# Seventh mixed row block in the feed-forward down-projection, with the SBUF tiles around it reassigned

A Trainium2 kernel in Tile, reviewed for correctness before it was run.

## The reference

~~~python
import jax, jax.numpy as jnp
from jax import lax
import numpy as np
D_MODEL = 1024
BATCH = 1
SEQ = 256
DEPTH = 2
A_HEADS = 8
A_HEAD_DIM = 64
A_PATTERNS = ((128, 1), (512, 4), (2048, 16))
A_WIDTH = A_HEADS * A_HEAD_DIM
B_GROUPS = 4
B_GROUP_DIM = 128
B_CHUNK = 128
B_WIDTH = B_GROUPS * B_GROUP_DIM
C_HEADS = 16
C_HEAD_DIM = 64
C_WIDTH = C_HEADS * C_HEAD_DIM
C_BLOCK = 256
C_TOPK = 3
C_QCHUNK = 32
D_FF = 2816
EPS = 1e-6
AB_IN_WIDTH = 3 * A_WIDTH + 2 * B_WIDTH
AB_MIX_WIDTH = A_WIDTH + B_WIDTH
N_EVEN = (DEPTH + 1) // 2
N_ODD = DEPTH // 2
kernel_name = 'hybrid_dilated_gmlp_moba_macaron'
def rms_norm(x, g):
    xf = x.astype(jnp.float32)
    y = xf * lax.rsqrt(jnp.mean(xf * xf, axis=-1, keepdims=True) + EPS)
    return (y * g.astype(jnp.float32)).astype(x.dtype)
def swiglu(x, w_gate, w_up, w_down):
    return (jax.nn.silu(x @ w_gate) * (x @ w_up)) @ w_down
def to_heads(t, n_heads, head_dim):
    b, s, _ = t.shape
    return t.reshape(b, s, n_heads, head_dim).transpose(0, 2, 1, 3)
def from_heads(t):
    b, h, s, hd = t.shape
    return t.transpose(0, 2, 1, 3).reshape(b, s, h * hd)
def dilated_window_attention(q, k, v, window, dilation):
    b, h, s, hd = q.shape
    w = window // dilation
    span = w * dilation
    sp = -(-s // span) * span
    nb = sp // span
    def to_sub(t):
        t = jnp.pad(t, ((0, 0), (0, 0), (0, sp - s), (0, 0)))
        t = t.reshape(b, h, sp // dilation, dilation, hd)
        t = jnp.swapaxes(t, 2, 3)
        return t.reshape(b, h, dilation, nb, w, hd)
    def with_prev(t):
        prev = jnp.pad(t[:, :, :, :-1], ((0, 0), (0, 0), (0, 0), (1, 0), (0, 0), (0, 0)))
        return jnp.concatenate([prev, t], axis=-2)
    qb = to_sub(q)
    kk = with_prev(to_sub(k))
    vv = with_prev(to_sub(v))
    scores = jnp.einsum('bhrnqd,bhrnkd->bhrnqk', qb, kk).astype(jnp.float32) * (hd ** -0.5)
    qi = jnp.arange(w)[:, None]
    kj = jnp.arange(2 * w)[None, :] - w
    dist = qi - kj
    band = (dist >= 0) & (dist <= w)
    has_prev = (jnp.arange(nb)[:, None, None] > 0) | (kj >= 0)[None]
    mask = band[None] & has_prev
    scores = jnp.where(mask, scores, -jnp.inf)
    m = jnp.max(scores, axis=-1, keepdims=True)
    p = jnp.exp(scores - m)
    l = jnp.sum(p, axis=-1, keepdims=True)
    out = jnp.einsum('bhrnqk,bhrnkd->bhrnqd', (p / l).astype(v.dtype), vv)
    lse = (m + jnp.log(l))[..., 0]
    def from_sub(t):
        rest = t.shape[5:]
        t = t.reshape((b, h, dilation, sp // dilation) + rest)
        t = jnp.swapaxes(t, 2, 3).reshape((b, h, sp) + rest)
        return t[:, :, :s]
    return from_sub(out), from_sub(lse)
def mixture_of_dilations(q, k, v):
    outs, lses = [], []
    for window, dilation in A_PATTERNS:
        o, lse = dilated_window_attention(q, k, v, window, dilation)
        outs.append(o.astype(jnp.float32))
        lses.append(lse)
    wts = jax.nn.softmax(jnp.stack(lses, axis=0), axis=0)
    return jnp.sum(wts[..., None] * jnp.stack(outs, axis=0), axis=0).astype(q.dtype)
def chunked_spatial_gating(u, v, v_norm_g, w_s, b_s):
    b, s, g, c = u.shape
    u = jax.nn.gelu(u)
    v = rms_norm(jax.nn.gelu(v), v_norm_g)
    sp = -(-s // B_CHUNK) * B_CHUNK
    v = jnp.pad(v, ((0, 0), (0, sp - s), (0, 0), (0, 0))).reshape(b, sp // B_CHUNK, B_CHUNK, g, c)
    causal = jnp.tril(jnp.ones((B_CHUNK, B_CHUNK), dtype=bool))
    ws = jnp.where(causal[None], w_s, jnp.zeros_like(w_s))
    mixed = jnp.einsum('gpq,bnqgc->bnpgc', ws, v) + jnp.swapaxes(b_s, 0, 1)[None, None, :, :, None]
    mixed = mixed.reshape(b, sp, g, c)[:, :s]
    return (u * mixed).reshape(b, s, g * c)
def ab_mixer(x, w_in, v_norm, w_s, b_s, w_out):
    z = x @ w_in
    qa, ka, va, ub, vb = jnp.split(
        z, [A_WIDTH, 2 * A_WIDTH, 3 * A_WIDTH, 3 * A_WIDTH + B_WIDTH], axis=-1)
    b, s, _ = x.shape
    a_out = mixture_of_dilations(to_heads(qa, A_HEADS, A_HEAD_DIM),
                                 to_heads(ka, A_HEADS, A_HEAD_DIM),
                                 to_heads(va, A_HEADS, A_HEAD_DIM))
    a_out = from_heads(a_out)
    b_out = chunked_spatial_gating(ub.reshape(b, s, B_GROUPS, B_GROUP_DIM),
                                   vb.reshape(b, s, B_GROUPS, B_GROUP_DIM),
                                   v_norm, w_s, b_s)
    return jnp.concatenate([a_out, b_out], axis=-1) @ w_out
def moba_attention(q, k, v):
    b, h, s, hd = q.shape
    sp = -(-s // C_BLOCK) * C_BLOCK
    pad = ((0, 0), (0, 0), (0, sp - s), (0, 0))
    q, k, v = jnp.pad(q, pad), jnp.pad(k, pad), jnp.pad(v, pad)
    nb = sp // C_BLOCK
    topk = min(C_TOPK, nb)
    kb = k.reshape(b, h, nb, C_BLOCK, hd)
    vb = v.reshape(b, h, nb, C_BLOCK, hd)
    k_mean = jnp.mean(kb.astype(jnp.float32), axis=3).astype(k.dtype)
    scale = hd ** -0.5
    n_chunks = sp // C_QCHUNK
    qc = jnp.moveaxis(q.reshape(b, h, n_chunks, C_QCHUNK, hd), 2, 0)
    bi = jnp.arange(b)[:, None, None, None]
    hi = jnp.arange(h)[None, :, None, None]
    block_ids = jnp.arange(nb)
    def one_chunk(args):
        c, qq = args
        start = c * C_QCHUNK
        own = start // C_BLOCK
        qpos = start + jnp.arange(C_QCHUNK)
        gate = jnp.einsum('bhqd,bhnd->bhqn', qq, k_mean).astype(jnp.float32)
        gate = jnp.where(block_ids < own, gate, -jnp.inf)
        _, idx = lax.top_k(gate, topk)
        valid = idx < own
        k_sel = kb[bi, hi, idx]
        v_sel = vb[bi, hi, idx]
        s_sel = jnp.einsum('bhqd,bhqtkd->bhqtk', qq, k_sel).astype(jnp.float32) * scale
        s_sel = jnp.where(valid[..., None], s_sel, -jnp.inf).reshape(b, h, C_QCHUNK, topk * C_BLOCK)
        k_own = lax.dynamic_index_in_dim(kb, own, axis=2, keepdims=False)
        v_own = lax.dynamic_index_in_dim(vb, own, axis=2, keepdims=False)
        s_own = jnp.einsum('bhqd,bhkd->bhqk', qq, k_own).astype(jnp.float32) * scale
        kpos = own * C_BLOCK + jnp.arange(C_BLOCK)
        s_own = jnp.where(kpos[None, :] <= qpos[:, None], s_own, -jnp.inf)
        p = jax.nn.softmax(jnp.concatenate([s_sel, s_own], axis=-1), axis=-1).astype(v.dtype)
        p_sel = p[..., :topk * C_BLOCK].reshape(b, h, C_QCHUNK, topk, C_BLOCK)
        p_own = p[..., topk * C_BLOCK:]
        return (jnp.einsum('bhqtk,bhqtkd->bhqd', p_sel, v_sel)
                + jnp.einsum('bhqk,bhkd->bhqd', p_own, v_own))
    out = lax.map(one_chunk, (jnp.arange(n_chunks), qc))
    out = jnp.moveaxis(out, 0, 2).reshape(b, h, sp, hd)
    return out[:, :, :s]
def c_mixer(x, w_in, w_out):
    q, k, v = jnp.split(x @ w_in, 3, axis=-1)
    o = moba_attention(to_heads(q, C_HEADS, C_HEAD_DIM),
                       to_heads(k, C_HEADS, C_HEAD_DIM),
                       to_heads(v, C_HEADS, C_HEAD_DIM))
    return from_heads(o) @ w_out
def setup_inputs(seed: int = 0) -> dict:
    key = jax.random.key(seed)
    ks = jax.random.split(key, 18)
    f32 = jnp.float32
    def nrm(k, shape, scale):
        return jax.random.normal(k, shape, f32) * scale
    def gain(k, shape):
        return 1.0 + 0.02 * jax.random.normal(k, shape, f32)
    return {
        'x': nrm(ks[0], (BATCH, SEQ, D_MODEL), 1.0),
        'ffn1_norm': gain(ks[1], (DEPTH, D_MODEL)),
        'ffn1_w_gate': nrm(ks[2], (DEPTH, D_MODEL, D_FF), D_MODEL ** -0.5),
        'ffn1_w_up': nrm(ks[3], (DEPTH, D_MODEL, D_FF), D_MODEL ** -0.5),
        'ffn1_w_down': nrm(ks[4], (DEPTH, D_FF, D_MODEL), D_FF ** -0.5),
        'mix_norm': gain(ks[5], (DEPTH, D_MODEL)),
        'ffn2_norm': gain(ks[6], (DEPTH, D_MODEL)),
        'ffn2_w_gate': nrm(ks[7], (DEPTH, D_MODEL, D_FF), D_MODEL ** -0.5),
        'ffn2_w_up': nrm(ks[8], (DEPTH, D_MODEL, D_FF), D_MODEL ** -0.5),
        'ffn2_w_down': nrm(ks[9], (DEPTH, D_FF, D_MODEL), D_FF ** -0.5),
        'ab_w_in': nrm(ks[10], (N_EVEN, D_MODEL, AB_IN_WIDTH), D_MODEL ** -0.5),
        'ab_v_norm': gain(ks[11], (N_EVEN, B_GROUPS, B_GROUP_DIM)),
        'ab_w_spatial': nrm(ks[12], (N_EVEN, B_GROUPS, B_CHUNK, B_CHUNK), B_CHUNK ** -0.5),
        'ab_b_spatial': gain(ks[13], (N_EVEN, B_GROUPS, B_CHUNK)),
        'ab_w_out': nrm(ks[14], (N_EVEN, AB_MIX_WIDTH, D_MODEL), AB_MIX_WIDTH ** -0.5),
        'c_w_in': nrm(ks[15], (N_ODD, D_MODEL, 3 * C_WIDTH), D_MODEL ** -0.5),
        'c_w_out': nrm(ks[16], (N_ODD, C_WIDTH, D_MODEL), C_WIDTH ** -0.5),
        'final_norm': gain(ks[17], (D_MODEL,)),
    }
def reference(x, ffn1_norm, ffn1_w_gate, ffn1_w_up, ffn1_w_down, mix_norm,
              ffn2_norm, ffn2_w_gate, ffn2_w_up, ffn2_w_down,
              ab_w_in, ab_v_norm, ab_w_spatial, ab_b_spatial, ab_w_out,
              c_w_in, c_w_out, final_norm):
    h = x
    for layer in range(DEPTH):
        h = h + 0.5 * swiglu(rms_norm(h, ffn1_norm[layer]),
                             ffn1_w_gate[layer], ffn1_w_up[layer], ffn1_w_down[layer])
        hn = rms_norm(h, mix_norm[layer])
        if layer % 2 == 0:
            i = layer // 2
            h = h + ab_mixer(hn, ab_w_in[i], ab_v_norm[i], ab_w_spatial[i],
                             ab_b_spatial[i], ab_w_out[i])
        else:
            i = layer // 2
            h = h + c_mixer(hn, c_w_in[i], c_w_out[i])
        h = h + 0.5 * swiglu(rms_norm(h, ffn2_norm[layer]),
                             ffn2_w_gate[layer], ffn2_w_up[layer], ffn2_w_down[layer])
    return rms_norm(h, final_norm)
_drawn_inputs = setup_inputs
def setup_inputs(seed=0):
    import zlib
    import numpy as np
    out = dict(_drawn_inputs(seed))
    spreads = {}
    factors = {'ffn1_norm': 4.632,
     'mix_norm': 3.743,
     'ffn2_norm': 5.67,
     'ab_v_norm': 8.0,
     'ab_b_spatial': 6.852,
     'final_norm': 2.871}
    for name, (base, spread) in spreads.items():
        noise = np.random.default_rng([zlib.crc32(name.encode()), seed]).standard_normal(out[name].shape)
        drawn = base * np.exp(spread * noise) if base else spread * noise
        out[name] = __import__('jax').numpy.asarray(drawn.astype(out[name].dtype))
    for name, factor in factors.items():
        out[name] = (out[name] * factor).astype(out[name].dtype)
    return out
~~~

## The kernel before

This version passed the check below.

Parts that the change does not touch are left out, as marked.

~~~python
import math
from contextlib import ExitStack
import numpy as np
import concourse.bass as bass
import concourse.tile as tile
from concourse import mybir
from concourse._compat import with_exitstack
F32 = mybir.dt.float32
F32R = mybir.dt.float32r
AF = mybir.ActivationFunctionType
ALU = mybir.AluOpType
S = 256
D = 1024
NT = S // 128
KD = D // 128
FF = 2816
FT = FF // 128
EPS = 1e-6
HD = 64
SCALE = HD ** -0.5
CH = 2048
PATTERNS = ((128, 1), (512, 4), (2048, 16))
RAW, SPL = 3, 4
PAIRS = 3
HEAT = 9
DOWN = [4, 6, 8, 0, 10, 12, 2, 14, 16, 18, 20]
MIXED = (6, 8, 10, 12, 14, 16)
LINE, SHIFT = 64, 16
EDGE, GAP = 56, 8
class Stream:
    def __init__(self, nc, pools):
        self.nc, (self.raw_pool, self.hi_pool, self.lo_pool) = nc, pools
        self.specs, self.raws, self.parts = [], {}, {}
        self.loaded = self.split = self.done = self.next = self.mixes = 0
        self.held = False
    def add(self, src, nk, w, shift=0, pieces=2, mixed=False):
        self.specs.append((src if isinstance(src, tuple) else (src,), nk, w, 4 if len(self.specs) < 2 else 2 if len(self.specs) < 6 else 1, shift,
                           0 if mixed else pieces))
    def load_one(self):
        for _ in self.load_parts():
            pass
    def load_parts(self):
        j = self.loaded
        src, nk, w, cuts, _, _ = self.specs[j]
        raw = self.raw_pool.tile([128, CH], F32, name="raw")
        to = raw[:, : nk * w].rearrange("p (k c) -> p k c", k=nk)
        n = nk // cuts
        c = w // len(src)
        for j, part in enumerate(src):
            part = part.rearrange("(k p) c -> p k c", p=128)
            for i in range(0, nk, n):
# ... lines 52 to 58 left out
    def split_parts(self):
# ... lines 60 to 64 left out
        hi, lo = (p.tile([128, CH + LINE], F32R, name=m)[:, shift : shift + n]
                  for p, m in ((self.hi_pool, "whi"), (self.lo_pool, "wlo")))
        self.parts[j] = tuple(t.rearrange("p (k c) -> p k c", k=nk) for t in (hi, lo))
        if not pieces:
            self.split_mixed(j, raw, hi, lo)
        else:
            h = n // pieces
            for a in range(0, n, h):
                self.split_piece(hi[:, a : a + h], lo[:, a : a + h], raw[:, a : a + h])
                yield
        self.split += 1
    def split_piece(self, hi, lo, raw):
        self.nc.scalar.activation(hi, raw, AF.Copy)
        self.nc.vector.tensor_sub(lo, raw, hi.bitcast(F32))
    def split_mixed(self, j, raw, hi, lo):
        nc = self.nc
        lead = self.mixes % 2 == 0
        self.mixes += 1
        b11, b12, b21, _ = (raw[:, i * 512 : (i + 1) * 512] for i in range(4))
        wx = self.mix_pool.tile([128, 3, 512], F32, name="wx")
        wxh, wxl = (self.mix_pool.tile([128, 3, 512], F32R, name=m) for m in ("wxh", "wxl"))
        nc.vector.tensor_sub(wx[:, :2, :], raw.rearrange("p (a b c) -> p a b c", a=2, b=2)[:, :, 1, :],
                             raw[:, :1024].rearrange("p (a c) -> p a c", a=2))
        if not lead:
            self.split_piece(hi[:, 1024:], lo[:, 1024:], raw[:, 1024:])
        nc.vector.tensor_add(b12, wx[:, 1, :], b11)
        nc.vector.tensor_sub(wx[:, 2, :], b21, b12)
        if lead:
            self.split_piece(wxh, wxl, wx)
            self.split_piece(hi[:, 1024:], lo[:, 1024:], raw[:, 1024:])
        self.split_piece(hi[:, :1024], lo[:, :1024], raw[:, :1024])
        if not lead:
            self.split_piece(wxh, wxl, wx)
        self.parts[j] += (wxh, wxl)
    def pump(self):
        n = len(self.specs)
        while True:
            if self.loaded < n and self.loaded - RAW < self.split:
                self.load_one()
            elif not self.held and self.split < self.loaded and self.split - SPL < self.done:
                self.split_one()
            else:
# ... lines 107 to 112 left out
    def take(self):
        self.pump()
        j = self.next
        self.next += 1
        return self.parts[j]
    def take_split(self):
        j = self.next
        self.next += 1
        return self.parts[j]
    def free_split(self):
        self.parts.pop(self.done)
        self.done += 1
    def free(self, n=1):
        for _ in range(n):
            self.parts.pop(self.done)
            self.done += 1
        self.pump()
@with_exitstack
def trunk(ctx: ExitStack, tc: tile.TileContext, a, out):
    nc = tc.nc
    x = a["x"][0]
    cp = ctx.enter_context(tc.tile_pool(name="cp", bufs=1))
    wk = ctx.enter_context(tc.tile_pool(name="wk", bufs=2))
    xp = ctx.enter_context(tc.tile_pool(name="xp", bufs=1))
    raw_pool = ctx.enter_context(tc.tile_pool(name="rawp", bufs=RAW, side="right"))
    ctx.enter_context(tc.tile_pool(name="edge", bufs=1, side="right")).tile([128, EDGE], F32, name="edge")
    hi_pool = ctx.enter_context(tc.tile_pool(name="hip", bufs=SPL, side="right"))
    lo_pool = ctx.enter_context(tc.tile_pool(name="lop", bufs=SPL, side="right"))
    ps = ctx.enter_context(tc.tile_pool(name="ps", bufs=8, space=bass.MemoryType.PSUM))
    def bank():
        return ps.tile([128, 512], F32, name="bank")
# ... lines 144 to 149 left out
    def add_ffn(wg, wu, wd):
# ... lines 151 to 157 left out
        for c in range(first, FF, 256):
            for m in (wg, wu):
                add_cols(m, c, 256)
        add_rows(wd, DOWN, MIXED)
    def add_rows(m, order, mixed=()):
        for k in order:
            st.add(m[k * 128 : (k + 2) * 128, :], 2, D, mixed=k in mixed)
    add_ffn(a["ffn1_w_gate"][0], a["ffn1_w_up"][0], a["ffn1_w_down"][0])
    wab = a["ab_w_in"][0]
# ... lines 167 to 183 left out
    add_ffn(a["ffn2_w_gate"][1], a["ffn2_w_up"][1], a["ffn2_w_down"][1])
    def rows(v, n):
        return bass.AP(tensor=v.tensor, offset=v.offset, ap=[[0, 128], [1, n]])
    gT = cp.tile([128, 6 * KD], F32, name="gT")
    xr = [cp.tile([128, D], F32, name=f"x{t}") for t in range(NT)]
    half_neg = cp.tile([128, 8], F32, name="half_neg")
    ident = cp.tile([128, 128], F32, name="ident")
# ... lines 191 to 194 left out
    warm = wk.tile([128, 128], F32, name="warm", bufs=1)
    nc.vector.memset(warm, 0.0)
    ones = cp.tile([128, 128], F32, name="ones")
    nc.gpsimd.memset(ones, 1.0)
    gain_of = [(0, 0), (1, 0), (2, 0), (0, 1), (1, 1), (2, 1)]
    def mm3(p, sh, sl, mh, ml, start, stop):
        nc.tensor.matmul(p, sh, mh, start=start, stop=False)
        nc.tensor.matmul(p, sh, ml, start=False, stop=False)
        nc.tensor.matmul(p, sl, mh, start=False, stop=stop)
    def split(hi, lo, src):
        nc.scalar.activation(hi, src, AF.Copy)
        nc.vector.tensor_sub(lo, src, hi.bitcast(F32))
    xT = {}
    def rsqrt(y, m, n):
        nc.gpsimd.tensor_tensor(y, m, half_neg[:, :n], op=ALU.pow)
    pend, rstd = {}, {}
    fg = {}
    class Norm:
        def __init__(self, t, nxt):
            self.t, self.nxt = t, nxt
            self.ss = wk.tile([128, 2], F32, name="ss")
            self.xn = wk.tile([128, D], F32, name="xn")
            pend[t] = self
        def add(self, h, bank, factor):
            sl = slice(h * 512, (h + 1) * 512)
            xs = xr[self.t][:, sl]
            if factor == 1.0:
                return nc.vector.tensor_add(xs, bank, xs)
            else:
                return nc.vector.scalar_tensor_tensor(xs, bank, factor, xs, op0=ALU.mult, op1=ALU.add)
        def square(self, h, engine=nc.scalar):
            sl = slice(h * 512, (h + 1) * 512)
            if engine is nc.vector:
                xs = xr[self.t][:, sl]
                nc.vector.tensor_tensor_reduce(self.xn[:, sl], xs, xs, 1.0 / D, 0.0, op0=ALU.mult, op1=ALU.add,
                                               accum_out=self.ss[:, h : h + 1])
                return
            return nc.scalar.activation(self.xn[:, sl], xr[self.t][:, sl], AF.Square, scale=1.0 / math.sqrt(D),
                                 accum_out=self.ss[:, h : h + 1])
        def root(self):
            m = wk.tile([128, 1], F32, name="ms")
            mean = nc.vector.tensor_scalar(m, self.ss[:, 0:1], self.ss[:, 1:2], EPS, op0=ALU.add, op1=ALU.add)
            y = wk.tile([128, 1], F32, name="rstd", bufs=4)
            rsqrt(y, m, 1)
            rstd[self.t] = y
            return mean
        def last_add(self, q, sl, bank, factor):
            xs = xr[self.t][:, sl]
            nc.vector.scalar_tensor_tensor(xs, bank, factor, xs, op0=ALU.mult, op1=ALU.add)
            if q == 1:
                sl = slice(512, 768)
                xs = xr[self.t][:, sl]
            if q < 2:
                nc.scalar.activation(self.xn[:, sl], xs, AF.Square, scale=1.0 / math.sqrt(D),
                                     accum_out=self.ss[:, q : q + 1])
            else:
                m = wk.tile([128, 1], F32, name="ms")
                nc.vector.tensor_tensor_reduce(self.xn[:, sl], xs, xs, 1.0 / D, self.m, op0=ALU.mult, op1=ALU.add,
                                               accum_out=m)
                rstd[self.t] = wk.tile([128, 1], F32, name="rstd", bufs=4)
                rsqrt(rstd[self.t], m, 1)
            nc.vector.tensor_mul(self.xg[:, sl], xs, fg[0][:, sl])
            if q == 1:
                self.m = wk.tile([128, 1], F32, name="ms")
                nc.vector.tensor_scalar(self.m, self.ss[:, 0:1], self.ss[:, 1:2], EPS, op0=ALU.add, op1=ALU.add)
        def stats(self):
            self.square(0)
            self.square(1)
            return self.root()
        def scale(self, engines=(nc.scalar, nc.scalar)):
            y = rstd[self.t]
            for h, e in enumerate(engines):
                sl = slice(h * 512, (h + 1) * 512)
                if e is nc.scalar:
                    e.activation(self.xn[:, sl], xr[self.t][:, sl], AF.Copy, scale=y)
                else:
                    e.tensor_scalar(self.xn[:, sl], xr[self.t][:, sl], y, None, op0=ALU.mult)
        def turn(self, engines=(nc.scalar, nc.scalar)):
            self.scale(engines)
# ... lines 274 to 280 left out
        def turn_parts(self, h, pairs=False):
# ... lines 282 to 284 left out
            for k in range(4):
                c = (h * 4 + k) * 128
                nc.tensor.transpose(p[k // 2][:, k % 2 * 128 : (k % 2 + 1) * 128], self.xn[:, c : c + 128], ident)
            for ks in ((0, 1), (2, 3)) if pairs else ((0,), (1,), (2,), (3,)):
                yield
# ... lines 290 to 293 left out
                    g = gT[:, (n * 2 + layer) * KD + kk : (n * 2 + layer) * KD + kk + 1]
                    args.append((p[i][:, j * 128 : (j + 1) * 128], xT["h"][:, kk, t, :], xT["l"][:, kk, t, :], g))
                for pk, hi, lo, g in args:
                    high = nc.scalar.activation(hi, pk, AF.Copy, scale=g)
                for pk, hi, lo, g in args:
                    low = nc.vector.scalar_tensor_tensor(lo, pk, g, hi.bitcast(F32), op0=ALU.mult, op1=ALU.subtract)
                self.turned = high, low
        def gained(self, h, engine):
            sl = slice(h * 512, (h + 1) * 512)
            engine.tensor_mul(self.xg[:, sl], xr[self.t][:, sl], fg[0][:, sl])
        def final(self, cut=512):
            y = rstd[self.t]
            for h, sl in enumerate((slice(0, cut), slice(cut, D))):
                if h == 0:
                    nc.scalar.activation(self.xn[:, sl], self.xg[:, sl], AF.Copy, scale=y)
                else:
                    nc.vector.tensor_scalar(self.xn[:, sl], self.xg[:, sl], y, None, op0=ALU.mult)
                (nc.scalar, nc.sync)[h].dma_start(out[0, self.t * 128 : (self.t + 1) * 128, sl], self.xn[:, sl])
    xp.tile([128, GAP], F32, name="gap")
    def new_xT():
        xT["h"] = xp.tile([128, KD, NT, 128], F32R, name="xTh")
        xT["l"] = xp.tile([128, KD, NT, 128], F32R, name="xTl")
    def rowwise(p, t, k0, w, ks):
        for k in ks:
# ... lines 318 to 320 left out
            nc.tensor.matmul(p, xl, w[0][:, k, :], start=False, stop=k0 + k == KD - 1)
    def colwise(p, w, c, x=None):
        for k in range(KD):
            cs = slice(c * 128, (c + 1) * 128)
# ... lines 325 to 333 left out
    def project(tiles, order, nfinal, factor, nxt, after=None, mixed={}, inside=None):
# ... lines 335 to 337 left out
        def started(t, h):
            first = (t, h) not in begun
            begun.add((t, h))
            return first
        def mixed_part(k, w):
            i = list(mixed).index(k)
            e = [[v[:, j, :] for v in mixed[k]] for j in range(3)]
            a = [[[v[:, k + j, t, :] for v in tiles] for t in range(NT)] for j in range(2)]
            b = [[[v[:, j, h * 512 : (h + 1) * 512] for v in w[:2]] for h in range(2)] for j in range(2)]
            x = [[v[:, j, :] for v in w[2:]] for j in range(3)]
            own = [((0, 0), a[1][0], b[1][0]), ((0, 1), e[2], b[1][1]), (1, a[0][0], b[0][0]), (6, e[1], b[0][1])]
            sums = [(5, e[0], x[0]), (7, a[0][1], x[1]), ((1, 0), a[1][1], x[2])]
            for n, (key, s, m) in enumerate(sums + own if i % 2 == 0 else own + sums):
                single = type(key) is int
                if key not in banks:
                    banks[key] = bank()
                first = i == 0 if single else started(*key)
                mm3(banks[key], *s, *m, first, single and i == len(mixed) - 1)
                if inside:
                    inside((i, n))
            if i < len(mixed) - 1:
                return
            p1, p5, p6, p7 = (banks[j] for j in (1, 5, 6, 7))
            x = [[xr[t][:, h * 512 : (h + 1) * 512] for h in range(2)] for t in range(NT)]
            u = st.mix_pool.tile([128, 3, 512], F32, name="wx")
            def onto(xs, v):
                nc.vector.scalar_tensor_tensor(xs, v, factor, xs, op0=ALU.mult, op1=ALU.add)
            onto(x[0][0], p1)
            nc.scalar.copy(u[:, 0, :], p1)
# ... lines 367 to 375 left out
        def part(t, k, w, kw, hs):
            for h in hs:
                if (t, h) not in banks:
                    banks[t, h] = bank()
            sh, sl = th[:, k, t, :], tl[:, k, t, :]
            last = k == order[-1]
            for h in hs:
# ... lines 383 to 386 left out
            for h in hs:
                cs = slice(h * 512, (h + 1) * 512)
                nc.tensor.matmul(banks[t, h], sl, w[0][:, kw, cs], start=False, stop=last)
        head = order[: len(order) - nfinal]
        w = None
        for i, k in enumerate(head):
            if i % 2 == 0:
                w = st.take()
            if k in mixed:
                mixed_part(k, w)
            elif k - 1 not in mixed:
                for t in range(NT):
                    part(t, k, w, i % 2, (0, 1))
            if i % 2 == 1:
                st.free()
            if after:
                after(i)
        tail = order[len(order) - nfinal :]
        ws = [st.take() for _ in range(nfinal // 2)]
        last = nxt == 6
        n0, n1 = Norm(0, nxt), Norm(1, nxt)
        if last:
            n0.xg, n1.xg = (st.mix_pool.tile([128, 3, 512], F32R, name=m).rearrange("p j c -> p (j c)")[:, :D].bitcast(F32)
                            for m in ("wxh", "wxl"))
        for h, i in [(h, 2 * c + i) for c in range(2) for h in range(2) for i in range(2)] if after else \
                [(h, i) for h in range(2) for i in range(4)]:
            k = tail[i]
            part(0, k, ws[i // 2], k % 2, (h,))
            if after and h == 0:
                after(len(head) + i)
            if i < 3:
                continue
            n0.add(h, banks[0, h], factor)
            if h == 0 and nxt in (2, 5):
                nc.scalar.activation(wk.tile([128, 1], F32, name="ms"), xr[0][:, :1], AF.Silu)
            if last:
                n0.gained(h, nc.vector)
        if last:
            for f in late:
                f()
        mean = n0.stats()
        with tc.issue_after(mean.ins):
            for f in () if last else late:
                f()
        if last:
            n0.final()
            rest = bank()
            for q, (c0, c1) in enumerate(((0, 512), (512, 768), (768, D))):
                b = rest[:, :256] if q == 2 else banks[1, q]
                for i, k in enumerate(tail):
                    w = [u[:, i % 2, c0:c1] for u in ws[i // 2]]
                    mm3(b[:, : c1 - c0], th[:, k, 1, :], tl[:, k, 1, :], *w, q == 2 and i == 0, k == order[-1])
                n1.last_add(q, slice(c0, D if q else c1), b, factor)
            n1.final(384)
            return
        for c, w in enumerate(ws):
            for h in range(2):
                for i in range(2):
                    part(1, tail[2 * c + i], w, tail[2 * c + i] % 2, (h,))
                    if c == 1 and h == 0 and i == 1:
                        n0.scale()
                        new_xT()
                        n0.turn_half(0)
                    if c == 1 and h == 1 and i == 0:
                        n0.turn_half(1)
                if c == 1:
                    add = n1.add(h, banks[1, h], factor)
                    square = n1.square(h)
        n1.root()
        if nxt == 1:
            behind(square, add, lambda: st.free(2))
    def mix_rows(pool, k, hm, e):
        a11, a21, a12, a22 = (hm[:, i * 128 : (i + 1) * 128] for i in range(4))
        e = e[:, :384].rearrange("p (j c) -> p j c", j=3)
        nc.vector.tensor_add(e[:, 0, :], a21, a22)
        nc.vector.tensor_sub(a21, a11, a21)
        nc.vector.tensor_sub(e[:, 1, :], e[:, 0, :], a11)
        nc.vector.tensor_sub(e[:, 2, :], a12, e[:, 1, :])
        parts = [pool.tile([128, 3, 128], F32R, name=f"{n}{k}") for n in ("seh", "sel")]
        split(*parts, e)
        return parts
    def heat(n):
        for _ in range(n):
            nc.tensor.matmul(bank()[:, :128], warm, warm, start=True, stop=True)
    def begin(bp, fp, pb):
        xgx = bp.tile([128, KD, S + 8], F32, name="xf")
        xgh, xgl = (bp.tile([128, KD, S], F32R, name=m) for m in ("xgh", "xgl"))
        xf = xgx[:, :, :S]
        def fetch(k, n, engine):
            engine.dma_start(xgx[:, k : k + n, :], a["xt"][:, k : k + n, :])
        fetch(0, 1, nc.sync)
        first = st.load_parts()
        next(first)
        nc.scalar.activation(wk.tile([128, 1], F32, name="ms"), half_neg[:, :1], AF.Copy)
# ... lines 481 to 494 left out
        def products(m, w, k0, k):
            for t in range(NT):
                nc.tensor.matmul(pb[t, m], xgh[:, k0 + k, t * 128 : (t + 1) * 128], w[0][:, k, :],
                                 start=k0 + k == 0, stop=False)
            for t in range(NT):
                nc.tensor.matmul(pb[t, m], xgl[:, k0 + k, t * 128 : (t + 1) * 128], w[0][:, k, :],
                                 start=False, stop=False)
            for t in range(NT):
                nc.tensor.matmul(pb[t, m], xgh[:, k0 + k, t * 128 : (t + 1) * 128], w[1][:, k, :],
                                 start=False, stop=k0 + k == KD - 1)
        def part(k):
# ... lines 506 to 510 left out
        for m in range(2):
            for t in range(NT):
                pb[t, m] = bank()
        for i in range(2):
            parts = st.split_parts()
            for k in range(4):
                part(4 * i + k)
                next(parts)
            for _ in parts:
                pass
            st.load_one()
            if i == 0:
                for t in range(NT):
                    nc.sync.dma_start(xr[t], x[t * 128 : (t + 1) * 128, :])
            w = st.take_split()
            for k in range(4):
# ... lines 527 to 535 left out
        for t in range(NT):
            pend[t].square(0)
            pend[t].square(1, nc.vector)
            pend[t].root()
        xg = [v.rearrange("p k (t c) -> p k t c", t=NT) for v in (xgh, xgl)]
        rb = bank()
        for t in range(NT):
            dg = bp.tile([128, 128], F32, name="dg", bufs=2)
            nc.vector.tensor_scalar(dg, ident, rstd[t], None, op0=ALU.mult)
            nc.tensor.matmul(rb[:, t * 128 : (t + 1) * 128], ones, dg, start=True, stop=True)
        rs = bp.tile([128, 2, S], F32, name="rs")
# ... lines 547 to 563 left out
        st.load_one()
        for m in range(2):
            w = st.take_split()
            p = bank()
            for j in range(2):
                colwise(p[:, j * S : (j + 1) * S], w, j, xg)
            st.free_split()
            pair.append(p)
        rs = rs.rearrange("p j c -> p (j c)")
        g = fp.tile([128, 512], F32, name="hm", bufs=2)
        nc.vector.tensor_mul(g, pair[0], rs)
        sil = fp.tile([128, 512], F32, name="sil", bufs=2)
        nc.scalar.activation(sil, g, AF.Silu)
        nc.vector.tensor_mul(g, sil, pair[1])
        hm = fp.tile([128, 512], F32, name="hm", bufs=2)
        nc.vector.tensor_mul(hm, g, rs)
        return hm
    def ffn(phase, begin=None):
        with ExitStack() as pools:
            fp = pools.enter_context(tc.tile_pool(name="fp", bufs=1))
            hT = [fp.tile([128, FT, NT, 128], F32R, name=n) for n in ("hTh", "hTl")]
            if phase == 5:
                fg[0] = fp.tile([128, D], F32, name="fg0")
                nc.scalar.dma_start(fg[0], rows(a["final_norm"], D))
            todo = []
            late = 4 if begin else 2
            def gated(pg, pu, r=None, name="hm"):
                n = pg.shape[-1]
                g = fp.tile([128, 512], F32, name="sil", bufs=2)[:, :n]
                hm = fp.tile([128, 512], F32, name=name, bufs=2)[:, :n]
                if r is None:
                    nc.scalar.activation(g, pg, AF.Silu)
                    nc.vector.tensor_mul(hm, g, pu)
                else:
                    nc.scalar.activation(g, pg, AF.Silu, scale=r)
                    nc.vector.scalar_tensor_tensor(hm, pu, r, g, op0=ALU.mult, op1=ALU.mult)
                return hm
            def finish(t, r=None):
                hm = gated(pb[t, 0], pb[t, 1], r, "hmt")
                def turn():
                    p = bank()
                    for j in range(late):
                        nc.tensor.transpose(p[:, j * 128 : (j + 1) * 128], hm[:, j * 128 : (j + 1) * 128], ident)
                    split(hT[0][:, :late, t, :], hT[1][:, :late, t, :],
                          p[:, : late * 128].rearrange("p (k c) -> p k c", k=late))
                todo.append(turn)
            def turn_all():
                for f in todo:
                    f()
                todo.clear()
            ws, pb = {}, {}
            def block(t, mid=None):
                p = bank()
                pb[t, 0], pb[t, 1] = p[:, :256], p[:, 256:]
                for i in range(2):
                    if t == 0:
                        ws[i] = st.take()
                    if i and mid:
                        rowwise(p, t, 4, ws[i], range(3))
                        mid()
                    rowwise(p, t, i * 4, ws[i], range(3, 4) if i and mid else range(4))
                    if t == 1:
                        st.free()
            def keep(k, hm):
                split(hT[0][:, k : k + 2], hT[1][:, k : k + 2], hm.rearrange("p (k t c) -> p k t c", k=2, t=NT))
            if begin:
                with tc.tile_pool(name="bp", bufs=1) as bp, tc.manual_schedule():
                    hm = begin(bp, fp, pb)
                    for t in range(NT):
                        finish(t, rstd[t])
                    keep(4, hm)
            else:
                block(0, lambda: pend[1].turn((nc.vector, nc.scalar)))
                behind(*pend[1].turned, lambda: finish(0), lambda: st.free(2))
                block(1)
                finish(1)
            mq = st.mix_pool = pools.enter_context(tc.tile_pool(name="mq", bufs=1))
            mixed = {}
            for k in range(6 if begin else 2, FT, 2):
                ps2 = []
                for _ in range(2):
                    p = bank()
                    w = st.take()
                    for j in range(2):
                        colwise(p[:, j * S : (j + 1) * S], w, j)
                    st.free()
                    ps2.append(p)
                    if not begin:
                        turn_all()
                hm = gated(*ps2)
                if k in MIXED:
                    mixed[k] = mix_rows(mq, k, hm, fp.tile([128, 512], F32, name="sil", bufs=2))
                keep(k, hm)
            turn_all()
            project(hT, [k + j for k in DOWN for j in range(2)], 4, 0.5, phase + 1, mixed=mixed)
    def make_attention(mp, mask_cols, nheads, v, mix, engine, mixed={}, seven=()):
        qs, ks, scs, probs, pts = {}, {}, {}, {}, {}
        mask = mp.tile([128, 384], F32, name="mask")
        nc.scalar.dma_start(mask, a["consts"][:, mask_cols])
        def put_q(p, bk):
            qq = mp.tile([128, S + LINE], F32, name="q", bufs=PAIRS)
            qs[p] = qq[:, SHIFT : SHIFT + S]
            nc.scalar.copy(qs[p], bk[:, :S])
        def put_k(p, bk):
            ks[p] = mp.tile([128, S], F32, name="k", bufs=PAIRS)
            nc.vector.tensor_copy(ks[p], bk[:, :S])
        def scores(h):
            p, j = divmod(h, 2)
            for g in (p, p + 1) if h % 4 == 0 else ():
                q, k = qs.pop(g), ks.pop(g)
                scs[g] = bank(), bank()
                for b, (c0, n) in enumerate(((0, 128), (128, 256))):
                    for i in range(2):
                        r = slice(i * 64, i * 64 + 64)
# ... lines 678 to 680 left out
            pr = mp.tile([128, 384], F32, name="pr", bufs=4)
            nm = wk.tile([128, 2], F32, name="nm")
            l = wk.tile([128, 2], F32, name="l")
            for b, (c0, n) in enumerate(((0, 128), (128, 256))):
                cs = slice(c0, c0 + n)
                nc.vector.tensor_tensor_reduce(pr[:, cs], sc[:, cs], mask[:, cs], -SCALE, 3e38,
# ... lines 687 to 689 left out
            rl = wk.tile([128, 2], F32, name="rl")
            nc.vector.reciprocal(rl, l)
            for b, (c0, n) in enumerate(((0, 128), (128, 256))):
                cs = slice(c0, c0 + n)
                e = nc.vector if h in (13, 15) else engine
                if e is nc.scalar:
                    nc.scalar.activation(pr[:, cs], pr[:, cs], AF.Copy, scale=rl[:, b : b + 1])
                else:
                    e.tensor_scalar(pr[:, cs], pr[:, cs], rl[:, b : b + 1], None, op0=ALU.mult)
            probs[h] = pr
        def turn(h):
# ... lines 701 to 705 left out
            if j == 0:
                pts[p] = mp.tile([128, 2, 384], F32, name="pt", bufs=3)
            nc.scalar.copy(pts[p][:, j, :], tp[:, :384])
        def weighted(p, o):
            pt = pts.pop(p)
            for t, (c0, n) in enumerate(((0, 256), (256, 128))):
                for j in range(2):
                    r = slice(j * 64, j * 64 + 64)
                    vs = slice(p * 128 + j * 64, p * 128 + j * 64 + 64)
                    last = nc.tensor.matmul(o[r, S - n : S], v[:, t, vs], pt[:, j, c0 : c0 + n],
                                            start=t == 0, stop=t == 1)
            return last
        def weighted_two(p):
            o = bank()
            with tc.issue_after(weighted(p + 1, o[:, S:]).ins):
                weighted(p, o[:, :S])
            if p in seven:
                hm = mp.tile([128, 512], F32, name="hm", bufs=2)
                nc.scalar.copy(hm, o)
                mixed[p] = mix_rows(st.mix_pool, p, hm, mp.tile([128, 512], F32, name="e"))
# ... lines 726 to 730 left out
    def mix_tiles(mp):
        return [mp.tile([128, KD, NT, 128], F32R, name=n) for n in ("mixh", "mixl")]
    def v_tile(mp, n):
        return mp.tile([128, NT, n], F32, name="vt")
# ... lines 735 to 737 left out
    def ab_mixer(phase):
        with tc.tile_pool(name="mp", bufs=1) as mp:
            mix = mix_tiles(mp)
            v = v_tile(mp, 512)
            vn = mp.tile([128, NT, 512], F32, name="vn")
            uT = mp.tile([128, 4, S], F32, name="uT")
            put_q, put_k, scores, turn, weighted = make_attention(mp, slice(0, 384), 8, v, mix, nc.scalar)
            vgain = mp.tile([128, 512], F32, name="vgain")
            nc.scalar.dma_start(vgain, rows(a["ab_v_norm"][0], 512))
            wsp = mp.tile([128, 4, 128], F32, name="wsp")
            nc.scalar.dma_start(wsp, a["ab_w_spatial"][0].rearrange("g p q -> p g q"))
            sbias = mp.tile([128, 512], F32, name="sbias")
            nc.scalar.dma_start(sbias, rows(a["ab_b_spatial"][0], 512))
            wsT = mp.tile([128, 4, 128], F32, name="wsT")
# ... lines 752 to 758 left out
            ws, pb = {}, {}
            def block(t, m, mid=None):
                pb[t, m] = bank()
                for i in range(2):
# ... lines 763 to 771 left out
            def keep_g(t):
                g = mp.tile([128, 512], F32, name="gv")
                nc.scalar.activation(g, pb[t, 1], AF.Gelu_apprx_tanh)
                ss = wk.tile([128, 4], F32, name="ssg")
# ... lines 776 to 778 left out
                m = wk.tile([128, 4], F32, name="msg")
                nc.vector.tensor_scalar(m, ss, 1.0 / 128, EPS, op0=ALU.mult, op1=ALU.add)
                y = wk.tile([128, 4], F32, name="rsg")
# ... lines 782 to 794 left out
            def mixing(g):
# ... lines 796 to 799 left out
                tmp = mp.tile([128, NT, 128], F32, name="tmp", bufs=2)
# ... lines 801 to 808 left out
            turn_spatial()
            for i, s in enumerate((2, 4, 5, 6)):
                at(s, mixing, i)
            for h, s in enumerate((10, 11, 11, 12, 14, 14, 15, 15)):
                at(s, turn, h)
            for h, s in enumerate((8, 8, 8, 8, 12, 12, 12, 12)):
                at(s, scores, h)
            for p, s in ((0, 13), (2, 16)):
# ... lines 817 to 827 left out
            for c in range(2):
                for put in (put_q, put_k):
# ... lines 830 to 832 left out
                        colwise(p[:, :S], w, j)
                        put(2 * c + j, p)
                        run_events(ev, slot)
                        slot += 1
                    st.free()
            project(mix, [4, 5, 6, 7, 0, 1, 3, 2], 4, 1.0, phase + 1, lambda i: run_events(ev, 12 + i))
            assert not ev
    def c_mixer(phase):
        with tc.tile_pool(name="mp", bufs=1) as mp, tc.tile_pool(name="mq", bufs=1) as mq:
            st.mix_pool = mq
            mixed = {}
            mix = mix_tiles(mp)
            v = v_tile(mp, D)
            put_q, put_k, scores, turn, weighted = make_attention(mp, slice(384, 768), 16, v, mix, nc.gpsimd,
                                                                  mixed, (0, 2))
            ws, pb = {}, {}
            def block(t, m, mid=None, turned=None):
                pb[t, m] = bank()
                for i in range(2):
                    if t == 0:
                        ws[m, i] = st.take()
                    if i and turned:
                        rowwise(pb[t, m], t, 4, ws[m, i], range(3))
                        turned()
                    rowwise(pb[t, m], t, i * 4, ws[m, i], range(3, 4) if i and turned else range(4))
                    if t == 1:
                        st.free()
                    if mid:
                        mid()
                cs = slice(m * 512, (m + 1) * 512)
                nc.vector.tensor_copy(v[:, t, cs], pb[t, m])
            ev = {}
            slot = 0
            def at(s, f, *args):
                ev.setdefault(s, []).append(lambda: f(*args))
            def step():
                nonlocal slot
                run_events(ev, slot)
                slot += 1
            for h, s in enumerate((6, 7, 7, 8, 10, 11, 11, 12, 14, 15, 15, 16, 18, 19, 19, (0, 0))):
                at(s, turn, h)
            for h, s in enumerate((4, 4, 4, 4, 8, 8, 8, 8, 12, 12, 12, 12, 16, 16, 16, 16)):
                at(s, scores, h)
            for p, s in ((0, 10), (2, 14), (4, (0, 3)), (6, (1, 1))):
# ... lines 877 to 892 left out
            block(1, 1, step)
            project(mix, [0, 1, 2, 3, 4, 5, 7, 6], 4, 1.0, phase + 1, lambda i: step(), mixed, lambda s: run_events(ev, s))
            assert not ev, ev.keys()
    Norm(0, 0)
# ... lines 897 to 916 left out
_INS = ['x', 'ffn1_w_gate', 'ffn1_w_up', 'ffn1_w_down', 'ffn2_w_gate', 'ffn2_w_up', 'ffn2_w_down',
        'ab_w_in', 'ab_v_norm', 'ab_w_spatial', 'ab_b_spatial', 'ab_w_out',
        'c_w_in', 'c_w_out', 'final_norm']
def kernel(**inputs):
# ... lines 921 to 933 left out
    for name in _INS + list(made):
        v = made[name] if name in made else np.ascontiguousarray(inputs[name])
        arrays[f"in_{name}"] = v
        args[name] = nc.dram_tensor(f"in_{name}", v.shape, mybir.dt.from_np(v.dtype), kind="ExternalInput").ap()
    out = nc.dram_tensor("out", (1, S, D), F32, kind="ExternalOutput").ap()
# ... lines 939 to 943 left out
~~~

## The change

The change extends the seven-product (Strassen-like) scheme of the feed-forward down-projection from six row blocks to seven by adding block 18 to `MIXED`, and reorders `DOWN` so that it starts with a mixed block. It double-buffers the mixed weight tiles `wxh`/`wxl` in the feed-forward phases through `st.homes = 2`, so splitting one block can overlap the matmuls of the one before. The SBUF for this comes from several places: the `hmt` tag is folded into `hm`, the first two mixed activations go into `xn` slots of `wk`, the final gain is kept in the two `sil` slots, and two temporaries of the opening phase move to `bp`. The attention mixer keeps the single-buffered order through `st.homes = 1`.

~~~diff
--- before.py
+++ after.py
@@ -22,10 +22,10 @@
 PATTERNS = ((128, 1), (512, 4), (2048, 16))
 RAW, SPL = 3, 4
 PAIRS = 3
 HEAT = 9
-DOWN = [4, 6, 8, 0, 10, 12, 2, 14, 16, 18, 20]
-MIXED = (6, 8, 10, 12, 14, 16)
+DOWN = [6, 8, 0, 10, 12, 2, 14, 16, 18, 4, 20]
+MIXED = (6, 8, 10, 12, 14, 16, 18)
 LINE, SHIFT = 64, 16
 EDGE, GAP = 56, 8
 class Stream:
     def __init__(self, nc, pools):
@@ -77,13 +77,13 @@
         self.nc.scalar.activation(hi, raw, AF.Copy)
         self.nc.vector.tensor_sub(lo, raw, hi.bitcast(F32))
     def split_mixed(self, j, raw, hi, lo):
         nc = self.nc
-        lead = self.mixes % 2 == 0
+        lead = self.homes == 1 and self.mixes % 2 == 0
         self.mixes += 1
         b11, b12, b21, _ = (raw[:, i * 512 : (i + 1) * 512] for i in range(4))
         wx = self.mix_pool.tile([128, 3, 512], F32, name="wx")
-        wxh, wxl = (self.mix_pool.tile([128, 3, 512], F32R, name=m) for m in ("wxh", "wxl"))
+        wxh, wxl = (self.mix_pool.tile([128, 3, 512], F32R, name=m, bufs=self.homes) for m in ("wxh", "wxl"))
         nc.vector.tensor_sub(wx[:, :2, :], raw.rearrange("p (a b c) -> p a b c", a=2, b=2)[:, :, 1, :],
                              raw[:, :1024].rearrange("p (a c) -> p a c", a=2))
         if not lead:
             self.split_piece(hi[:, 1024:], lo[:, 1024:], raw[:, 1024:])
@@ -208,8 +208,11 @@
     def rsqrt(y, m, n):
         nc.gpsimd.tensor_tensor(y, m, half_neg[:, :n], op=ALU.pow)
     pend, rstd = {}, {}
     fg = {}
+    def last_gain(sl):
+        h = sl.start // 512
+        return fg[h][:, sl.start - h * 512 : sl.stop - h * 512]
     class Norm:
         def __init__(self, t, nxt):
             self.t, self.nxt = t, nxt
             self.ss = wk.tile([128, 2], F32, name="ss")
@@ -252,9 +255,9 @@
                 nc.vector.tensor_tensor_reduce(self.xn[:, sl], xs, xs, 1.0 / D, self.m, op0=ALU.mult, op1=ALU.add,
                                                accum_out=m)
                 rstd[self.t] = wk.tile([128, 1], F32, name="rstd", bufs=4)
                 rsqrt(rstd[self.t], m, 1)
-            nc.vector.tensor_mul(self.xg[:, sl], xs, fg[0][:, sl])
+            nc.vector.tensor_mul(self.xg[:, sl], xs, last_gain(sl))
             if q == 1:
                 self.m = wk.tile([128, 1], F32, name="ms")
                 nc.vector.tensor_scalar(self.m, self.ss[:, 0:1], self.ss[:, 1:2], EPS, op0=ALU.add, op1=ALU.add)
         def stats(self):
@@ -299,9 +302,9 @@
                     low = nc.vector.scalar_tensor_tensor(lo, pk, g, hi.bitcast(F32), op0=ALU.mult, op1=ALU.subtract)
                 self.turned = high, low
         def gained(self, h, engine):
             sl = slice(h * 512, (h + 1) * 512)
-            engine.tensor_mul(self.xg[:, sl], xr[self.t][:, sl], fg[0][:, sl])
+            engine.tensor_mul(self.xg[:, sl], xr[self.t][:, sl], last_gain(sl))
         def final(self, cut=512):
             y = rstd[self.t]
             for h, sl in enumerate((slice(0, cut), slice(cut, D))):
                 if h == 0:
@@ -346,9 +349,9 @@
             b = [[[v[:, j, h * 512 : (h + 1) * 512] for v in w[:2]] for h in range(2)] for j in range(2)]
             x = [[v[:, j, :] for v in w[2:]] for j in range(3)]
             own = [((0, 0), a[1][0], b[1][0]), ((0, 1), e[2], b[1][1]), (1, a[0][0], b[0][0]), (6, e[1], b[0][1])]
             sums = [(5, e[0], x[0]), (7, a[0][1], x[1]), ((1, 0), a[1][1], x[2])]
-            for n, (key, s, m) in enumerate(sums + own if i % 2 == 0 else own + sums):
+            for n, (key, s, m) in enumerate(own + sums if st.homes == 1 and i % 2 else sums + own):
                 single = type(key) is int
                 if key not in banks:
                     banks[key] = bank()
                 first = i == 0 if single else started(*key)
@@ -405,9 +408,9 @@
         ws = [st.take() for _ in range(nfinal // 2)]
         last = nxt == 6
         n0, n1 = Norm(0, nxt), Norm(1, nxt)
         if last:
-            n0.xg, n1.xg = (st.mix_pool.tile([128, 3, 512], F32R, name=m).rearrange("p j c -> p (j c)")[:, :D].bitcast(F32)
+            n0.xg, n1.xg = (st.mix_pool.tile([128, 3, 512], F32R, name=m, bufs=st.homes).rearrange("p j c -> p (j c)")[:, :D].bitcast(F32)
                             for m in ("wxh", "wxl"))
         for h, i in [(h, 2 * c + i) for c in range(2) for h in range(2) for i in range(2)] if after else \
                 [(h, i) for h in range(2) for i in range(4)]:
             k = tail[i]
@@ -461,9 +464,13 @@
         nc.vector.tensor_add(e[:, 0, :], a21, a22)
         nc.vector.tensor_sub(a21, a11, a21)
         nc.vector.tensor_sub(e[:, 1, :], e[:, 0, :], a11)
         nc.vector.tensor_sub(e[:, 2, :], a12, e[:, 1, :])
-        parts = [pool.tile([128, 3, 128], F32R, name=f"{n}{k}") for n in ("seh", "sel")]
+        if pool is wk:
+            both = wk.tile([128, D], F32, name="xn").bitcast(F32R)
+            parts = [both[:, c : c + 384].rearrange("p (j c) -> p j c", j=3) for c in (0, 384)]
+        else:
+            parts = [pool.tile([128, 3, 128], F32R, name=f"{n}{k}") for n in ("seh", "sel")]
         split(*parts, e)
         return parts
     def heat(n):
         for _ in range(n):
@@ -569,38 +576,35 @@
                 colwise(p[:, j * S : (j + 1) * S], w, j, xg)
             st.free_split()
             pair.append(p)
         rs = rs.rearrange("p j c -> p (j c)")
-        g = fp.tile([128, 512], F32, name="hm", bufs=2)
+        g = bp.tile([128, 512], F32, name="g")
         nc.vector.tensor_mul(g, pair[0], rs)
         sil = fp.tile([128, 512], F32, name="sil", bufs=2)
         nc.scalar.activation(sil, g, AF.Silu)
         nc.vector.tensor_mul(g, sil, pair[1])
-        hm = fp.tile([128, 512], F32, name="hm", bufs=2)
+        hm = bp.tile([128, 512], F32, name="gh")
         nc.vector.tensor_mul(hm, g, rs)
         return hm
     def ffn(phase, begin=None):
         with ExitStack() as pools:
             fp = pools.enter_context(tc.tile_pool(name="fp", bufs=1))
             hT = [fp.tile([128, FT, NT, 128], F32R, name=n) for n in ("hTh", "hTl")]
-            if phase == 5:
-                fg[0] = fp.tile([128, D], F32, name="fg0")
-                nc.scalar.dma_start(fg[0], rows(a["final_norm"], D))
             todo = []
             late = 4 if begin else 2
-            def gated(pg, pu, r=None, name="hm"):
+            def gated(pg, pu, r=None):
                 n = pg.shape[-1]
                 g = fp.tile([128, 512], F32, name="sil", bufs=2)[:, :n]
-                hm = fp.tile([128, 512], F32, name=name, bufs=2)[:, :n]
+                hm = fp.tile([128, 512], F32, name="hm", bufs=2)[:, :n]
                 if r is None:
                     nc.scalar.activation(g, pg, AF.Silu)
                     nc.vector.tensor_mul(hm, g, pu)
                 else:
                     nc.scalar.activation(g, pg, AF.Silu, scale=r)
                     nc.vector.scalar_tensor_tensor(hm, pu, r, g, op0=ALU.mult, op1=ALU.mult)
                 return hm
             def finish(t, r=None):
-                hm = gated(pb[t, 0], pb[t, 1], r, "hmt")
+                hm = gated(pb[t, 0], pb[t, 1], r)
                 def turn():
                     p = bank()
                     for j in range(late):
                         nc.tensor.transpose(p[:, j * 128 : (j + 1) * 128], hm[:, j * 128 : (j + 1) * 128], ident)
@@ -636,8 +640,9 @@
                 block(0, lambda: pend[1].turn((nc.vector, nc.scalar)))
                 behind(*pend[1].turned, lambda: finish(0), lambda: st.free(2))
                 block(1)
                 finish(1)
+            st.mixes, st.homes = 0, 2
             mq = st.mix_pool = pools.enter_context(tc.tile_pool(name="mq", bufs=1))
             mixed = {}
             for k in range(6 if begin else 2, FT, 2):
                 ps2 = []
@@ -651,11 +656,15 @@
                     if not begin:
                         turn_all()
                 hm = gated(*ps2)
                 if k in MIXED:
-                    mixed[k] = mix_rows(mq, k, hm, fp.tile([128, 512], F32, name="sil", bufs=2))
+                    mixed[k] = mix_rows(wk if k in MIXED[:2] else mq, k, hm, fp.tile([128, 512], F32, name="sil", bufs=2))
                 keep(k, hm)
             turn_all()
+            if phase == 5:
+                for h in range(2):
+                    fg[h] = fp.tile([128, 512], F32, name="sil", bufs=2)
+                    nc.scalar.dma_start(fg[h], rows(a["final_norm"][h * 512 : (h + 1) * 512], 512))
             project(hT, [k + j for k in DOWN for j in range(2)], 4, 0.5, phase + 1, mixed=mixed)
     def make_attention(mp, mask_cols, nheads, v, mix, engine, mixed={}, seven=()):
         qs, ks, scs, probs, pts = {}, {}, {}, {}, {}
         mask = mp.tile([128, 384], F32, name="mask")
@@ -838,9 +847,9 @@
             project(mix, [4, 5, 6, 7, 0, 1, 3, 2], 4, 1.0, phase + 1, lambda i: run_events(ev, 12 + i))
             assert not ev
     def c_mixer(phase):
         with tc.tile_pool(name="mp", bufs=1) as mp, tc.tile_pool(name="mq", bufs=1) as mq:
-            st.mix_pool = mq
+            st.mix_pool, st.mixes, st.homes = mq, 0, 1
             mixed = {}
             mix = mix_tiles(mp)
             v = v_tile(mp, D)
             put_q, put_k, scores, turn, weighted = make_attention(mp, slice(384, 768), 16, v, mix, nc.gpsimd,
~~~

## The check

The check is the build for the chip, then a run in the instruction-level simulator with its race detector on. The run must end, and the outputs must be finite and agree with the reference within bounds. The ways it can end:

A. it passes
B. a data race: two accesses to the same memory (SBUF, PSUM or DRAM) that nothing orders, a PSUM bank conflict among them
C. a semaphore race: a wait that different increments can meet, or an increment or clear that is not ordered with a wait and can change what the wait sees
D. deadlock or hang: instructions wait on each other for ever, whether the build finds the cycle, the simulator stops, or the run times out
E. NaN or inf turns up in an output or on the way
F. wrong values: finite, but they differ from the reference by more than the check allows
G. a read of memory that was never written or still holds another tile's data, or an access out of bounds
H. the build refuses the kernel: no space, an operand or instruction that the hardware rules do not allow, or a check of the builder such as low-precision accumulation
I. the chip stops the program with an error

## The review, before the run

**`hm` slots in the opening phase (least trust).** `finish` used to write a tile tagged `hmt` with two slots of its own. Now `gated` always takes `fp.tile([128, 512], F32, name="hm", bufs=2)`. `finish` also defers its reader: `turn` is appended to `todo` and runs only in `turn_all()`.

- In phases 2, 3 and 5 the loop calls `turn_all()` under `if not begin:` right after the first `colwise` group. That comes before `hm = gated(*ps2)` asks for a third `hm`. Two slots are enough there.
- In phase 0 `begin` is set, so that call is skipped. The only `turn_all()` stands after the whole loop `for k in range(6 ...)`.
  - `finish(0, ...)` and `finish(1, ...)` fill both `hm` slots, and their last readers are transposes traced after k = 20.
  - The loop needs eight more `hm` tiles. The first, at k = 6, needs a third slot.

Reordering could help only if the transposes could run early. Each writes a fresh `p = bank()`, and tiles of tag `bank` are first written in code order. That bank therefore comes after the loop's 16 banks, and PSUM has 8.

- At k = 6, Silu can write `sil` and free the gate bank. The `tensor_mul` into `hm` cannot start, so the up bank stays held.
- The `sil` tile for `mix_rows` at k = 6 is first written from that `hm`, so it is stuck. The `sil` tile for k = 8 comes after it in tag order, so no later gate bank is freed either.
- Held banks are then the up bank of 6, both banks of 8, 10 and 12, and the gate bank of 14: 1 + 6 + 1 = 8. The up matmuls of 14 find no bank, and the transposes' banks stand behind them.

The cycle is: `hm` for k = 6 waits for the transposes, the transposes wait for a bank behind the loop's banks, and those wait for the `tensor_mul` into `hm` for k = 6. Moving `g` and `gh` to `bp` removes two earlier `hm` users but does not help here.

**`xn` reuse in `mix_rows`.** Blocks 6 and 8 take the two `xn` slots. The last uses of `xn` by the previous norms come before that, either in `turn` or in the opening squares. The new `n0` and `n1` write `xn` only after the mixed matmuls of 6 and 8. The 384 + 384 columns fit in 1024. Writes and matmul reads both go through the `F32R` view.

**`sil` for `fg`.** `fg[0]` and `fg[1]` are requested after the loop and no later `sil` follows, so two slots suffice. `last_gain` maps 0:512 to `fg[0]`, 512:768 to `fg[1][:, 0:256]` and 768:1024 to `fg[1][:, 256:512]`. The row slice passes its offset through `v.offset`.

**`wxh`/`wxl`, `homes`, `mixes`.** `homes` is not set in `__init__`, but every phase with mixed specs sets it before they can be split, because look-ahead is four. The final `xg` tiles use the same `bufs=st.homes`. `c_mixer` resets `mixes` to 0, so its lead order and its `inside` slots are unchanged.

**Accumulation in `project`.** Mixed blocks appear in `DOWN` in dict order, 6 to 18, so `i` runs 0 to 6 and all sit in the head of nine pairs. The tail is 4 and 20. Starting with a mixed block is already exercised in `c_mixer`. Seven banks plus (1,1) makes eight, as before.

**SBUF space.** `mq` grows from 36,864 to 46,080 bytes per partition. `fp` shrinks by 4,096 from `hmt`, and by 4,096 more in phase 5 from `fg0`. The worst phase grows by 1,024 bytes. From the visible tiles it stays about 2 KiB under 224 KiB, with hidden tiles a small doubt.

**Numerics.** One more mixed block adds little rounding in a hi/lo split.

Chances: A 6%, B 1%, C 1%, D 85%, E 0%, F 2%, G 1%, H 4%, I 0%.

Forecast: D.

## The result

The version deadlocked.

~~~text
DeadlockException: Deadlock detected!
Tile hm_633 (needed by I-635, InstTensorTensor from kernel.py::600) is waiting for a slot of tag 'hm' (without tag= or offset=, a tile's tag is its name) of pool 'fp' (bufs=2); all of that tag's slots are held by hm_480, hm_484.
Tile bank_1089 (needed by I-1090, InstMatmult from kernel.py::330) is waiting for a slot of tag 'bank' (without tag= or offset=, a tile's tag is its name) of pool 'ps' (bufs=8); all of that tag's slots are held by bank_1032, bank_575, bank_646, bank_703, bank_774, bank_831, bank_903, bank_960.
Tile whi_1138 (needed by I-1140, InstActivation from kernel.py::77) is waiting for a slot of tag 'whi' (without tag= or offset=, a tile's tag is its name) of pool 'hip' (bufs=4); all of that tag's slots are held by whi_1009, whi_1081, whi_880, whi_952.
Tile raw_1144 (needed by I-1145, InstDMACopy from kernel.py::52) is waiting for a slot of tag 'raw' (without tag= or offset=, a tile's tag is its name) of pool 'rawp' (bufs=3); all of that tag's slots are held by raw_1015, raw_1087, raw_958.
If the tiles on a line above must be live at the same time, raise bufs= for their tag or give some of them another tag.
  line 948, in kernel: with tile.TileContext(nc) as tc:
~~~

## The repair

A later version passed the same check. Against the failing version:

~~~diff
--- before.py
+++ after.py
@@ -647,25 +647,23 @@
             for k in range(6 if begin else 2, FT, 2):
                 ps2 = []
                 for _ in range(2):
                     p = bank()
                     w = st.take()
                     for j in range(2):
                         colwise(p[:, j * S : (j + 1) * S], w, j)
                     st.free()
                     ps2.append(p)
-                    if not begin:
-                        turn_all()
+                    turn_all()
                 hm = gated(*ps2)
                 if k in MIXED:
                     mixed[k] = mix_rows(wk if k in MIXED[:2] else mq, k, hm, fp.tile([128, 512], F32, name="sil", bufs=2))
                 keep(k, hm)
-            turn_all()
             if phase == 5:
                 for h in range(2):
                     fg[h] = fp.tile([128, 512], F32, name="sil", bufs=2)
                     nc.scalar.dma_start(fg[h], rows(a["final_norm"][h * 512 : (h + 1) * 512], 512))
             project(hT, [k + j for k in DOWN for j in range(2)], 4, 0.5, phase + 1, mixed=mixed)
     def make_attention(mp, mask_cols, nheads, v, mix, engine, mixed={}, seven=()):
         qs, ks, scs, probs, pts = {}, {}, {}, {}, {}
         mask = mp.tile([128, 384], F32, name="mask")
         nc.scalar.dma_start(mask, a["consts"][:, mask_cols])
~~~

## Which parts matter

Each of these was run through the same check:

- only the part of the repair at lines 656 to 657 (from `if not begin:`) of the failing version: passed the check
- only the part of the repair at lines 662 to 662 (from `turn_all()`) of the failing version: read memory that it had not written, or went out of bounds ("RuntimeError: Attempt to read data for sbuf tensor hTh_100 (id: 17) accessed memory that's uninitialized")

## Why

**The fault.** The change drops the separate tag `hmt`. `gated` now always writes `fp.tile([128, 512], F32, name="hm", bufs=2)`, so `finish` and the loop share two slots. `finish` defers its reader: the transposes of `hm` run only when `turn_all()` is called. With `begin` set (phase 0), the call under `if not begin:` is skipped, and the only call stands after the loop over k.

**Code order in phase 0.**

1. `finish(0)` and `finish(1)` write the first two `hm` tiles of `fp`, because the opening's own temporaries moved to `bp`. These are the holders, `hm_480` and `hm_484`.
2. At k = 6, `nc.vector.tensor_mul(hm, g, pu)` in `gated` first writes a third `hm`. This is the waiter, `hm_633` at line 600.
3. The trips up to k = 20 follow.
4. Only then come the transposes that read the two holders.

So the waiter stands before the instructions that would free its slots. Running the transposes early would need banks. Each `turn` writes a fresh `p = bank()`, which comes after the loop's 16 banks in tag order, and PSUM has eight.

**The counts in the message.** The blocked multiply keeps the up bank of k = 6. From that point the printed bank numbers alternate by about 57 (gate to up of one trip) and 71 or 72 (to the next trip).

- `bank_575`, just before `hm_633`, is the up bank of 6.
- 646 and 703 belong to 8, 774 and 831 to 10, 903 and 960 to 12.
- 1032 is the gate bank of 14.

That makes eight. `bank_1089` is the up bank of 14, needed by a `colwise` matmul at line 330. The transposes' banks stand behind it. The cycle is: `hm_633` waits for the transposes, the transposes wait for banks behind `bank_1089`, and `bank_1089` waits for banks held back by the multiply into `hm_633`.

The `whi` and `raw` lines follow from this. With the `colwise` matmuls stopped, split weights are not consumed, so the next split and the next load find no slot.

**The repair.** The part at lines 656 to 657 makes `turn_all()` unconditional, and alone it passed. In phase 0 the transposes now come after the gate matmuls of k = 6, before that trip's `gated` asks for a third `hm`. Their banks come second and third in the loop's order, so they can be had. The holders are read and released before the request. This cures the cycle and does not merely silence the check.

Deleting the trailing `turn_all()` at line 662 has no part in the cure. With the first part in place, `todo` is already empty there. Deleted alone, it means the closures of phase 0 never run, so the first four blocks of `hT` stay unwritten; the run stopped on an uninitialized read of `hTh_100`. That run got past the build, which agrees with the late transposes being what held the two slots.

**Not settled.** The message has no line for `sil`. That the Silu of k = 8 stays behind the unwritten `sil` tile of `mix_rows` for k = 6 rests on the tag-order rule; the held gate banks agree with it. Giving `finish` its own tag again should also break the cycle, at the cost of 4,096 bytes of SBUF per partition, which may not be free; not run.

## On a chip

The build found the cycle, so no program reached a chip. If these waits were emitted as they stand, the chip would hang too: each wait in the cycle, made of data dependencies and Tile's order of slots, needs another of them to end first, and the Trainium skill's "Debugging Trainium Hangs" page names an unsatisfiable set of waits as a usual cause of kernel hangs.

## The review in hindsight

The review was right, in letter and in cause. The deciding step was to ask where the last reader of each `finish` tile stands in phase 0, not only how many `hm` tiles exist: "The only `turn_all()` stands after the whole loop". It treated phases 2, 3 and 5 separately and found two slots enough there, which the passing repair agrees with.

It then closed the escape that would have made the forecast wrong, a reordering of the transposes, through the order of `bank` tiles. Its count, "1 + 6 + 1 = 8", with the up matmuls of 14 as the first to find no bank, matches the eight holders and `bank_1089` in the message.

The suspicions it closed (the `xn` reuse, `fg` in the `sil` slots, SBUF space, the accumulation order) are untouched by the repair, and the repaired version passed with all of them in place. The message does not show the review's step through `sil` directly, but nothing contradicts it.

## What to carry to other kernels

When two tags are merged into one, find the last reader of every tile in code order, in every phase and on every side of each condition. A tile whose reader is put off in a closure or a todo list holds its slot, in code order, at least until the line that calls that reader; if a request beyond the tag's slots stands before that line, check whether the reader can run early, including whether its own output tile is queued behind others of its tag. Before deleting a late flush call, make sure an earlier one covers every path: here the deletion alone left the first four blocks of `hTh` unwritten.
